# A change to a kernel

A Trainium2 kernel in raw Bass. Each change is traced through the code before it is run; then its result is given, and at the end why.

## The inputs

From the reference program:

~~~python
D_MODEL = 1024
BATCH = 1
SEQ = 1024
DEPTH = 1
DEC_BATCH = 8
DEC_SEQ = 4
PAST_LEN = 4096
PAGE_SIZE = 128
HEAD_DIM = 64
N_HEADS_A = 8
N_KV_A = 4
GQA_GROUP = N_HEADS_A // N_KV_A
N_HEADS_B = 8
DILATED_BRANCHES = ((128, 1), (512, 4), (2048, 16))
MAX_WINDOW = 2048
Q_BLOCK = 128
D_FF = 2816
CONV_W = 3
PLE_DIM = 256
RMS_EPS = 1e-6
NEG_INF = -1e30
ATTN_SCALE = HEAD_DIM ** -0.5
WIDTH_A_Q = N_HEADS_A * HEAD_DIM
WIDTH_A_KV = N_KV_A * HEAD_DIM
WIDTH_B = N_HEADS_B * HEAD_DIM
D_MIX = WIDTH_A_Q + WIDTH_B
D_IN = WIDTH_A_Q + 2 * WIDTH_A_KV + N_HEADS_A + 3 * WIDTH_B
SPLIT_POINTS = (WIDTH_A_Q,
                WIDTH_A_Q + WIDTH_A_KV,
                WIDTH_A_Q + 2 * WIDTH_A_KV,
                WIDTH_A_Q + 2 * WIDTH_A_KV + N_HEADS_A,
                WIDTH_A_Q + 2 * WIDTH_A_KV + N_HEADS_A + WIDTH_B,
                WIDTH_A_Q + 2 * WIDTH_A_KV + N_HEADS_A + 2 * WIDTH_B)
kernel_name = 'hymba_fox_dilated_convffn_step'
def setup_inputs(seed: int = 0) -> dict:
    key = jax.random.key(seed)
    ks = iter(jax.random.split(key, 40))
    nrm = lambda shape, scale: scale * jax.random.normal(next(ks), shape, jnp.float32)
    gain = lambda: 1.0 + nrm((DEPTH, D_MODEL), 0.1)
    n_pages = PAST_LEN // PAGE_SIZE
    n_pool = (DEC_BATCH * n_pages * 5) // 4
    win_len = min(MAX_WINDOW, PAST_LEN)
    perm = jax.random.permutation(next(ks), n_pool)
    page_table = perm[:DEC_BATCH * n_pages].reshape(DEC_BATCH, n_pages).astype(jnp.int32)
    return {
        'x_prompt': nrm((BATCH, SEQ, D_MODEL), 1.0),
        'x_sample': nrm((DEC_BATCH, DEC_SEQ, D_MODEL), 1.0),
        'p_prompt': nrm((DEPTH, BATCH, SEQ, PLE_DIM), 1.0),
        'p_sample': nrm((DEPTH, DEC_BATCH, DEC_SEQ, PLE_DIM), 1.0),
        'cache_fox_k': nrm((DEPTH, n_pool, PAGE_SIZE, N_KV_A, HEAD_DIM), 1.0),
        'cache_fox_v': nrm((DEPTH, n_pool, PAGE_SIZE, N_KV_A, HEAD_DIM), 1.0),
        'cache_fox_logf': jax.nn.log_sigmoid(2.5 + nrm((DEPTH, n_pool, PAGE_SIZE, N_HEADS_A), 1.0)),
        'cache_win_k': nrm((DEPTH, DEC_BATCH, win_len, N_HEADS_B, HEAD_DIM), 1.0),
        'cache_win_v': nrm((DEPTH, DEC_BATCH, win_len, N_HEADS_B, HEAD_DIM), 1.0),
        'state_conv': nrm((DEPTH, DEC_BATCH, CONV_W - 1, 2 * D_FF), 1.0),
        'page_table': page_table,
        'g_attn_pre': gain(),
        'w_in': nrm((DEPTH, D_MODEL, D_IN), D_MODEL ** -0.5),
        'b_forget': jax.random.uniform(next(ks), (DEPTH, N_HEADS_A), jnp.float32, 1.0, 4.0),
        'w_out': nrm((DEPTH, D_MIX, D_MODEL), D_MIX ** -0.5),
        'g_attn_post': gain(),
        'g_ffn_pre': gain(),
        'w_up': nrm((DEPTH, D_MODEL, 2 * D_FF), D_MODEL ** -0.5),
        'conv_w': nrm((DEPTH, CONV_W, 2 * D_FF), CONV_W ** -0.5),
        'conv_b': nrm((DEPTH, 2 * D_FF), 0.01),
        'w_down': nrm((DEPTH, D_FF, D_MODEL), D_FF ** -0.5),
        'g_ffn_post': gain(),
        'g_ple': gain(),
        'w_ple_gate': nrm((DEPTH, D_MODEL, D_MODEL), D_MODEL ** -0.5),
        'w_ple': nrm((DEPTH, PLE_DIM, D_MODEL), PLE_DIM ** -0.5),
    }
def setup_inputs(seed=0):
    import zlib
    import numpy as np
    out = dict(_drawn_inputs(seed))
    spreads = {}
    factors = {'conv_b': 7.087, 'g_ple': 4.817}
    for name, (base, spread) in spreads.items():
        noise = np.random.default_rng([zlib.crc32(name.encode()), seed]).standard_normal(out[name].shape)
        drawn = base * np.exp(spread * noise) if base else spread * noise
        out[name] = __import__('jax').numpy.asarray(drawn.astype(out[name].dtype))
    for name, factor in factors.items():
        out[name] = (out[name] * factor).astype(out[name].dtype)
    return out
~~~

## The kernel

This version passes the check below. Parts that the changes do not touch are left out, as marked.

~~~python
import numpy as np
import concourse.bass as bass
from concourse import mybir
from contextlib import ExitStack
F32 = mybir.dt.float32
F32R = mybir.dt.float32r
BF16 = mybir.dt.bfloat16
I32 = mybir.dt.int32
ALU = mybir.AluOpType
ACT = mybir.ActivationFunctionType
AX = mybir.AxisListType
ds = bass.ds
D_MODEL = 1024
SEQ = 1024
DEC_BATCH = 8
DEC_SEQ = 4
PAST_LEN = 4096
PAGE = 128
HEAD = 64
HEADS_A = 8
KV_A = 4
GROUP_A = HEADS_A // KV_A
HEADS_B = 8
# ... lines 24 to 27 left out
SCALE = HEAD ** -0.5
NEG = -1e30
N_PAGES = PAST_LEN // PAGE
P = 128
N_NEW = DEC_BATCH * DEC_SEQ
TOK = SEQ + N_NEW
KT = D_MODEL // P
TILES = [(t * P, P) for t in range(SEQ // P)] + [(SEQ, N_NEW)]
NT = len(TILES)
NPT = SEQ // P
CH = 512
LOGF_COL = 2 * CH
CHUNK_COLS = [0, CH, LOGF_COL + HEADS_A, LOGF_COL + HEADS_A + CH, LOGF_COL + HEADS_A + 2 * CH]
NC = len(CHUNK_COLS)
# ... lines 42 to 47 stand in the diff
    with ExitStack() as ctx:
        sb = lambda n, s, t=F32: ctx.enter_context(nc.sbuf_tensor(n, s, t))
        pb = lambda n, s, t=F32: ctx.enter_context(nc.psum_tensor(n, s, t))
        sem = lambda n: nc.alloc_semaphore(n)
        x_in = sb("p_x_in", [P, 2, D_MODEL])
        gain = sb("p_gain", [P, D_MODEL])
# ... lines 54 to 85 left out
        normed = sem("p_normed")
# ... lines 87 to 103 left out
        def evacuated(eng, c, t):
            if t % 2 == 0:
                eng.wait_ge(z_act, len(act_tiles) * c + t // 2 + 1)
            else:
                eng.wait_ge(z_dve, len(dve_tiles) * c + t // 2 + 1)
# ... lines 109 to 127 left out
        with nc.Block() as block:
            @block.sync
            def _(sp):
                def load_x(t):
                    t0, n = TILES[t]
                    if t >= 2:
                        sp.wait_ge(normed, t - 1)
# ... lines 135 to 150 left out
                for c in range(NC):
                    for t in range(NT):
# ... lines 153 to 155 left out
                        for c0, cols, rows in destinations(c, t):
                            sp.dma_start(rows, z_out[:TILES[t][1], t % 3, c0:c0 + cols]).then_inc(stored[t % 3], 16)
# ... lines 158 to 174 left out
            def _(act):
# ... lines 176 to 186 left out
                def square_tile(t):
                    n = TILES[t][1]
                    act.wait_ge(x_loaded[t % 2], 16 * (t // 2 + 1))
                    nc.scalar.activation(square[:n, :], x_in[:n, t % 2, :], ACT.Square,
                                         accum_out=mean_sq[:n, t:t + 1]).then_inc(squared, 1)
# ... lines 192 to 223 left out
            def _(dve):
# ... lines 225 to 279 left out
                bias = b_f[:, None, :].broadcast_to([P, NT, HEADS_A])
# ... lines 281 to 290 left out
            def _(pe):
                def transpose_tile(t):
                    n = TILES[t][1]
                    pe.wait_ge(normed, t + 1)
# ... lines 295 to 323 left out
def build_tables(nc, d, sh):
    with ExitStack() as ctx:
        sb = lambda n, s, t=F32: ctx.enter_context(nc.sbuf_tensor(n, s, t))
        sem = lambda n: nc.alloc_semaphore(n)
# ... lines 328 to 341 left out
        with nc.Block() as block:
            @block.gpsimd
            def _(pool):
                nc.gpsimd.iota(dist_i[:, :], pattern=[[-1, SEQ]], base=SEQ - P, channel_multiplier=1).then_inc(pool_step, 1)
                nc.gpsimd.memset(sh["ones"][:, :], 1.0).then_inc(pool_step, 1)
                nc.gpsimd.memset(sh["ident_bf"][:, :], 0.0).then_inc(pool_step, 1)
                nc.gpsimd.memset(sh["mask_bf"][:, :], 0.0).then_inc(pool_step, 1)
# ... lines 349 to 356 left out
            def _(pe):
# ... lines 358 to 360 left out
                nc.tensor.matmul(p_totals[:, :, :], sh["ones"][:, :], lf, start=True, stop=True).then_inc(sums_ready, 1)
            @block.vector
            def _(dve):
                steps = [0]
                def chained(ins):
                    steps[0] += 1
                    ins.then_inc(dve_step, 1)
                    dve.wait_ge(dve_step, steps[0])
                dve.wait_ge(pool_step, 1)
                chained(nc.vector.tensor_copy(sh["dist"][:, :], dist_i[:, :]))
                chained(nc.vector.tensor_scalar(count[:, :], sh["dist"][:, :], 128.0, None, ALU.is_le))
                for n, reach in ((3, 512.0), (15, 2048.0)):
                    chained(nc.vector.tensor_scalar(bits_i[:, :], dist_i[:, :], n, None, ALU.bitwise_and))
                    chained(nc.vector.tensor_scalar(near[:, :], bits_i[:, :], 0.0, None, ALU.is_equal))
                    chained(nc.vector.scalar_tensor_tensor(out=term[:, :], in0=sh["dist"][:, :], scalar=reach,
                                                           in1=near[:, :], op0=ALU.is_le, op1=ALU.mult))
                    chained(nc.vector.tensor_tensor(count[:, :], count[:, :], term[:, :], ALU.add))
                chained(nc.vector.scalar_tensor_tensor(out=count[:, :], in0=sh["dist"][:, :], scalar=0.0,
                                                       in1=count[:, :], op0=ALU.is_ge, op1=ALU.mult))
                chained(nc.vector.tensor_scalar(near[:, :], count[:, :], 1.0, None, ALU.max))
                dve.wait_ge(act_step, 1)
                chained(nc.vector.tensor_scalar(term[:, :], count[:, :], 0.0, NEG, ALU.is_equal, ALU.mult))
                chained(nc.vector.tensor_tensor(sh["log_count"][:, :], near[:, :], term[:, :], ALU.add))
                for h in range(HEADS_B):
                    last = nc.vector.memset(sh["neg_slope"][:, h:h + 1], -2.0 ** (-8.0 * (h + 1) / HEADS_B))
# ... lines 386 to 391 left out
                chained(nc.vector.tensor_tensor_scan(flat(sums), flat(carry), flat(totals), 0.0, ALU.mult, ALU.add))
                chained(nc.vector.tensor_tensor(totals[:, :, :], totals[:, :, :], sums[:, :, :], ALU.subtract))
                chained(nc.vector.tensor_tensor(sh["neg_c"][:, :, :], totals[:, :, :], p_within[:, :, :], ALU.subtract))
            @block.scalar
            def _(act):
                act.wait_ge(dve_step, 12)
                nc.scalar.activation(near[:, :], near[:, :], ACT.Ln).then_inc(act_step, 1)
def prompt_attention(nc, d, sh, kind):
    NK = 1 if kind == "A" else 2
# ... lines 401 to 406 stand in the diff
        n_ = kind.lower() + "_"
        sb = lambda n, s, t=F32: ctx.enter_context(nc.sbuf_tensor(n_ + n, s, t))
        pb = lambda n, s, t=F32: ctx.enter_context(nc.psum_tensor(n_ + n, s, t))
# ... lines 410 to 424 stand in the diff
        denom = sb("denom", [P, 4])
        recip = sb("recip", [P, 4])
# ... lines 427 to 475 stand in the diff
                kv = ("fk_p", "fv_p") if kind == "A" else ("wk_p", "wv_p")
                for i in range(PAIRS):
                    if i >= 1:
                        sp.wait_ge(high_ready, 2 * i)
                        sp.wait_ge(low_ready, 2 * i)
                    sp.dma_start(q_raw[:, :, :, :].rearrange("p t h e -> p t (h e)"),
                                 d["q_scratch"][0:SEQ, col0 + i * P:col0 + (i + 1) * P]
                                 .rearrange("(t p) e -> p t e", p=P)).then_inc(q_loaded, 16)
# ... lines 484 to 668 stand in the diff
    SEQS = DEC_BATCH // GROUPS
    RUNS = GROUPS * HEADS_A * SEQS
    with ExitStack() as ctx:
        sb = lambda n, s, t=F32: ctx.enter_context(nc.sbuf_tensor("c_" + n, s, t))
        pb = lambda n, s, t=F32: ctx.enter_context(nc.psum_tensor("c_" + n, s, t))
        sem = lambda n: nc.alloc_semaphore("c_" + n)
# ... lines 675 to 688 left out
        dist = sb("dist", [P, WIN_ROWS, HEADS_B, DEC_SEQ])
# ... lines 690 to 700 left out
        with nc.Block() as block:
# ... lines 702 to 775 left out
            def _(dve):
                steps = [0]
                def chained(ins):
                    steps[0] += 1
                    ins.then_inc(dve_step, 1)
# ... lines 781 to 841 left out
def sample_attention(nc, d, sh, kind):
    A = kind == "A"
    ROWS = N_PAGES // 2 if A else WIN_ROWS
    KEYSETS = N_PAGES if A else WIN_ROWS
    PAIRS = KV_A // 2 if A else HEADS_B // 2
    G = GROUP_A if A else 1
    QC = 2 * G * DEC_SEQ
    QN = PAIRS * QC
    KW = PAIRS * P
    HALVES = KW // HALF
    col0 = 0 if A else CH
    TURNS = DEC_BATCH // 2
    with ExitStack() as ctx:
        n_ = "d" + kind.lower() + "_"
        sb = lambda n, s, t=F32: ctx.enter_context(nc.sbuf_tensor(n_ + n, s, t))
        pb = lambda n, s, t=F32: ctx.enter_context(nc.psum_tensor(n_ + n, s, t))
        sem = lambda n: nc.alloc_semaphore(n_ + n)
        K_RING = ROWS if A else 2 * ROWS
        k_in = sb("k_in", [P, K_RING, CH])
        v_in = sb("v_in", [P, 2, KEYSETS, HALVES, HALF + 1])
        k_t = sb("k_t", [P, 2, CH])
# ... lines 863 to 869 left out
        probs = sb("probs", [P, 2, KEYSETS + 1, QN])
        part_max = sb("part_max", [P, 2, QN])
        all_max = sb("all_max", [P, 2, QN])
        recip = sb("recip", [QN, 2, HALVES])
        out_all = sb("out_all", [QN, DEC_BATCH, HALVES, HALF])
        p_scores = pb("p_scores", [P, 2, KEYSETS * QN if A else CH])
        p_turn = pb("p_turn", [P, 2, CH])
# ... lines 877 to 879 left out
        BATCH = ROWS // 4 if A else ROWS
        k_loaded = [sem(f"k_loaded{s}") for s in range(K_RING // BATCH)]
        v_loaded = [sem(f"v_loaded{s}") for s in range(2)]
        set_pe, set_dve = sem("set_pe"), sem("set_dve")
        turned = sem("turned")
        turn_act, turn_dve = sem("turn_act"), sem("turn_dve")
        scored = sem("scored")
        biased = sem("biased")
# ... lines 888 to 890 left out
        exped = sem("exped")
        ones_ready = sem("ones_ready")
        weighed = sem("weighed")
        recip_ready = sem("recip_ready")
        out_ready = sem("out_ready")
        spare = sem("spare")
# ... lines 897 to 901 left out
        def load_pages(eng, i, b, cache):
            keys = cache == "cache_fox_k"
            for r0 in range(0, ROWS, BATCH):
# ... lines 905 to 914 left out
                for e in range(2 * BATCH):
                    row, half = n + e // 2, e % 2
                    dst = k_in[:, row % K_RING, half * KW:(half + 1) * KW] if keys else v_in[:, b, row % ROWS * 2 + half, 0, 0:HALF]
                    done = k_loaded[n % K_RING // BATCH] if keys else v_loaded[b]
                    src = d[cache][0].rearrange("n s h e -> n s (h e)")[ds(ids[e], 1)].rearrange("o s e -> (o s) e")
                    eng.dma_start(dst, src).then_inc(done, 16)
        def load_window(eng, i, b, cache):
# ... lines 922 to 927 left out
            src = d[cache][0].rearrange("b s h e -> b s (h e)")[ds(2 * i + b, 1)].rearrange("o s e -> (o s) e")
# ... lines 929 to 944 left out
        with nc.Block() as block:
            @block.sync
            def _(sp):
# ... lines 948 to 963 left out
                for h in range(QN // DEC_SEQ):
                    f, c0 = divmod(h // G * HEAD, HALF)
# ... lines 966 to 987 left out
            def _(pe):
# ... lines 989 to 1001 left out
                with pe.Fori(0, TURNS) as i:
                    def turn(n):
                        b, r = divmod(n, ROWS)
                        if r % BATCH == 0:
                            uses = 2 * ROWS // K_RING
                            pe.wait_ge(k_loaded[n % K_RING // BATCH], K_LOADS * (uses * i + n // K_RING + 1))
                        pe.wait_ge(turn_act if n % 2 == 0 else turn_dve, ROWS * i + n // 2 + 1)
                        for j in range(4):
                            last = nc.tensor.transpose(p_turn[:, n % 2, j * P:(j + 1) * P],
                                                       k_in[:, n % K_RING, j * P:(j + 1) * P], sh["ident"][:, :])
                        last.then_inc(turned, 1)
                    def score(n):
                        b, r = divmod(n, ROWS)
                        pe.wait_ge(turn_act if n % 2 == 0 else turn_dve, ROWS * i + n // 2 + 2)
                        for j in range(4):
                            pair, keys = block_of(r, j)
                            c0 = keys * QN + pair * QC
                            nc.tensor.matmul(p_scores[:, b, c0:c0 + QC], k_t[:, n % 2, j * P:(j + 1) * P],
                                             q_blocks[:, ds(2 * i + b, 1), pair, :], start=True, stop=True)
# ... lines 1021 to 1046 left out
            def _(act):
                act.sem_inc(turn_act, 1)
                with act.Fori(0, TURNS) as i:
                    def evacuate(n):
                        act.wait_ge(turned, K_RING + 2 * ROWS * i + n + 1)
                        nc.scalar.copy(k_t[:, n % 2, :], p_turn[:, n % 2, :]).then_inc(turn_act, 1)
                    def exp(b):
                        act.wait_ge(shifted, 2 * i + b + 1)
                        act.wait_ge(weighed, 2 * i + b + 1)
                        nc.scalar.activation(probs[:, b], logits[:, b], ACT.Exp).then_inc(exped, 1)
# ... lines 1057 to 1063 left out
            def _(dve):
# ... lines 1065 to 1071 left out
                copies = 0
                for kv in range(2 * PAIRS):
                    pair, kh = divmod(kv, 2)
                    for g in range(G):
                        tile, row = (kv, g * HEAD) if A else (pair, kh * HEAD)
                        src = p_turn[row:row + HEAD, 0, tile * N_NEW:(tile + 1) * N_NEW]\
# ... lines 1078 to 1086 left out
                    def evacuate(n):
                        dve.wait_ge(turned, K_RING + 2 * ROWS * i + n + 1)
                        nc.vector.tensor_copy(k_t[:, n % 2, :], p_turn[:, n % 2, :]).then_inc(turn_dve, 1)
# ... lines 1090 to 1114 left out
                    def normalise(b):
                        dve.wait_ge(weighed, 2 + 2 * i + b + 1)
                        for f, p_out in enumerate(p_outs):
                            last = nc.vector.reciprocal(recip[:, b, f:f + 1], p_out[:QN, b, 64 + HALF:64 + HALF + 1])
                        last.then_inc(recip_ready, 1)
                        dve.wait_ge(recip_ready, 2 * i + b + 1)
                        for f, p_out in enumerate(p_outs):
                            last = nc.vector.tensor_scalar(
                                out_all[:, ds(2 * i + b, 1), f, :].rearrange("p o e -> p (o e)"),
                                p_out[:QN, b, 64:64 + HALF], recip[:, b, f:f + 1], None, ALU.mult)
                        last.then_inc(out_ready, 1)
# ... lines 1126 to 1148 left out
        sb = lambda n, s, t=F32: ctx.enter_context(nc.sbuf_tensor("o_" + n, s, t))
        pb = lambda n, s, t=F32: ctx.enter_context(nc.psum_tensor("o_" + n, s, t))
        sem = lambda n: nc.alloc_semaphore("o_" + n)
# ... lines 1152 to 1162 left out
        p_turn = pb("p_turn", [P, 2, D_MODEL])
# ... lines 1164 to 1169 left out
        turned, turn_read = sem("turned"), sem("turn_read")
# ... lines 1171 to 1245 left out
                        nc.tensor.transpose(p_sum[:, 0:4 * KT], gains_in[:, :], sh["ident"][:4 * KT, :4 * KT])
# ... lines 1247 to 1256 left out
                    nc.tensor.matmul(p_sum[:, 0:PIECE], sh["ones"][:, :], sum_sq[:, q, :],
                                     start=True, stop=True).then_inc(sum_done, 1)
# ... lines 1259 to 1310 left out
                    nc.vector.tensor_tensor(mix_lo[:, k, :], sh["rows_t"][:, k, :], mix_hi[:, k, :].bitcast(F32),
                                            ALU.subtract).then_inc(mix_lo_ready, 1)
# ... lines 1313 to 1336 left out
        sb = lambda n, s, t=F32: ctx.enter_context(nc.sbuf_tensor("f_" + n, s, t))
        pb = lambda n, s, t=F32: ctx.enter_context(nc.psum_tensor("f_" + n, s, t))
        sem = lambda n: nc.alloc_semaphore("f_" + n)
# ... lines 1340 to 1352 left out
        before = sb("before", [P, UT, 2 + STATE])
# ... lines 1354 to 1357 left out
        p_turn = pb("p_turn", [P, CH])
# ... lines 1359 to 1378 left out
        turned, turn_read, cleared = sem("turned"), sem("turn_read"), sem("cleared")
        spare = sem("spare")
# ... lines 1381 to 1496 left out
                    nc.tensor.matmul(p_sum[:, 0:PIECE], sh["ones"][:, :], sum_sq[:, :], start=True, stop=True)\
# ... lines 1498 to 1647 left out
                def normalise(p):
                    def low(k):
                        dve.wait_ge(xn_hi_ready, KT * p + k + 1)
                        nc.vector.tensor_tensor(xn_lo[:, k, :], xn[:, k % 2, :], xn_hi[:, k, :].bitcast(F32),
                                                ALU.subtract).then_inc(xn_lo_ready, 1)
                    for k in range(KT):
                        if k >= 2:
                            dve.wait_ge(xn_lo_ready, KT * p + k - 1)
                        nc.vector.scalar_tensor_tensor(out=xn[:, k % 2, :], in0=x_t[:, k, p * PIECE:(p + 1) * PIECE],
                                                       scalar=gains[:, 1, k:k + 1], in1=rstd[:, :],
                                                       op0=ALU.mult, op1=ALU.mult).then_inc(xn_ready, 1)
                        if k >= 1:
                            low(k - 1)
                    low(KT - 1)
# ... lines 1662 to 1733 left out
        sb = lambda n, s, t=F32: ctx.enter_context(nc.sbuf_tensor("g_" + n, s, t))
        pb = lambda n, s, t=F32: ctx.enter_context(nc.psum_tensor("g_" + n, s, t))
        sem = lambda n: nc.alloc_semaphore("g_" + n)
# ... lines 1737 to 1760 left out
        turned, out_act, out_dve = sem("turned"), sem("out_act"), sem("out_dve")
# ... lines 1762 to 1817 left out
                    nc.tensor.matmul(p_sum[:, 0:PIECE], sh["ones"][:, :], sum_sq[:, q, :], start=True, stop=True)\
# ... lines 1819 to 1942 left out
        sh = tensors(ctx, {"ident": ([P, P],), "ones": ([P, P],), "logf": ([P, NT, HEADS_A],)})
        first = nc.snapshot_sems()
        norm_and_project(nc, d, sh)
        sh |= tensors(ctx, {"rows_t": ([P, KT, TOK],), "gains": ([P, 4, KT],), "taps": ([P, 4, UT],), "eps": ([P, 1],)})
# ... lines 1947 to 1951 left out
                sh |= tensors(prompt, {"dist": ([P, SEQ],), "log_count": ([P, SEQ],), "neg_c": ([P, HEADS_A, NPT],)})
# ... lines 1953 to 2018 left out
~~~

## The check

Each version is built for the chip and then run in the instruction-level simulator with its race detector on. The run must end, and the outputs must be finite and agree with the reference within bounds. A version can fail by a data race, a semaphore race, a deadlock, NaN or inf, wrong values, a read of memory that it has not written, or a refusal by the build. The simulator fills memory that was never written with NaN and refuses most reads of bytes that still belong to an earlier tile.

## Change 1, to the kernel above

~~~diff
--- before.py
+++ after.py
@@ -42,6 +42,7 @@
 DENSE_ROWS = 4
 WIN_ROWS = DENSE_ROWS + (WINDOW - DENSE_ROWS * P) // (P * 16 // DEC_SEQ)
 HALF = 2 * P
+QB_ORDER = [4, 0, 5, 1, 6, 2, 7, 3]
 RMAX = bass.bass_isa.ReduceOp.max
 RADD = bass.bass_isa.ReduceOp.add
 def norm_and_project(nc, d, sh):
@@ -401,6 +402,9 @@
     KW = NK * HEAD
     PAIRS = 4
     UNITS = 2 * NPT
+    ALL = PAIRS * UNITS
+    ORDER = QB_ORDER
+    COPIES = 2 // NK
     TILE0 = 0 if kind == "A" else CH // P
     col0 = 0 if kind == "A" else CH
     with ExitStack() as ctx:
@@ -410,15 +414,15 @@
         sem = lambda n: nc.alloc_semaphore(n_ + n)
         q_raw = sb("q_raw", [P, NPT, 2, HEAD])
         k_raw = sb("k_raw", [P, NPT, NK, HEAD])
-        v_raw = sb("v_raw", [P, NPT, 2 * HEAD])
+        v_raw = sb("v_raw", [P, 2, NPT, 2 * HEAD])
         q_parts = sb("q_parts", [P, NPT, 2, 2, HEAD])
         k_high = sb("k_high", [P, NPT, NK, 2, HEAD])
         k_low = sb("k_low", [P, NPT, NK, 2, HEAD])
-        diag = sb("diag", [P, 2, NPT, P])
-        q_t = sb("q_t", [P, 2, SEQ], F32R)
-        kh_t = sb("kh_t", [P, NK, SEQ], F32R)
-        kl_t = sb("kl_t", [P, NK, SEQ], F32R)
-        bias = sb("bias", [P, 2, SEQ])
+        diag = sb("diag", [P, 2, NPT, P]) if kind == "A" else None
+        q_t = sb("q_t", [P, 2, 2, SEQ], F32R)
+        kh_t = sb("kh_t", [P, 2, NK, SEQ], F32R)
+        kl_t = sb("kl_t", [P, 2, NK, SEQ], F32R)
+        bias = sb("bias", [P, 2, 2, SEQ])
         probs = sb("probs", [P, 4, SEQ])
         probs_t = sb("probs_t", [P, 2, NPT, 2, P])
         neg_max = sb("neg_max", [P, 4])
@@ -427,49 +431,62 @@
         p_scores = pb("p_scores", [P, 2, SEQ])
         p_turn = pb("p_turn", [P, 2, CH])
         p_out = pb("p_out", [P, 2, CH])
-        q_loaded, k_loaded = sem("q_loaded"), sem("k_loaded")
-        v_loaded = sem("v_loaded")
-        high_ready, low_ready, diag_ready = sem("high_ready"), sem("low_ready"), sem("diag_ready")
+        q_loaded, k_loaded, v_loaded = sem("q_loaded"), sem("k_loaded"), sem("v_loaded")
+        high_ready, low_ready = sem("high_ready"), sem("low_ready")
+        diag_ready = sem("diag_ready")
         turned = sem("turned")
         turn_act, turn_dve = sem("turn_act"), sem("turn_dve")
-        scored = sem("scored")
-        biased = sem("biased")
-        exped = sem("exped")
+        scored, biased, exped = sem("scored"), sem("biased"), sem("exped")
         summed = sem("summed")
         normed = sem("normed")
         weighed = sem("weighed")
         out_read = sem("out_read")
-        bias_ready = sem("bias_ready")
-        spare = sem("spare")
         stack_events = [("q", h, half) for h in range(2) for half in range(2)]
         stack_events += [(part, h, half) for part in ("kh", "kl") for h in range(NK) for half in range(2)]
         if kind == "A":
             stack_events += [("bias", h, half) for h in range(2) for half in range(2)]
-        units = [(h, qb) for qb in range(NPT) for h in range(2)]
-        groups = []
-        for u, (h, qb) in enumerate(units):
+        NS = len(stack_events)
+        def unit(u):
+            i, v = divmod(u, UNITS)
+            return i, v % 2, ORDER[v // 2], u // 2
+        events, step_events, stack_end = [], [], {}
+        STACK_STEPS = (3, 3, 4, 5, 5, 6, 7, 7, 8, 9, 10, 11)
+        for s in stack_events:
+            events.append((0,) + s)
+        stack_end[0] = len(events) - 1
+        for u in range(ALL):
+            i, h, qb, _ = unit(u)
+            mine = []
             for b0 in range(0, qb + 1, 4):
-                groups.append((u, b0, min(4, qb + 1 - b0)))
-        NS, NG = len(stack_events), len(groups)
-        NE = NS + NG
-        assert NS % 2 == 0 and NE % 2 == 0
-        groups_of = lambda u: [g for g, x in enumerate(groups) if x[0] == u]
-        def wait_turned(eng, i, e):
-            eng.wait_ge(turned, NE * i + e + 1)
-        def stack_evacuate(eng, i, e, copy):
-            what, h, half = stack_events[e]
-            to = {"q": q_t, "kh": kh_t, "kl": kl_t, "bias": bias}[what]
-            wait_turned(eng, i, e)
-            copy(to[:, h, half * CH:(half + 1) * CH], p_turn[:, e % 2, :])\
-                .then_inc(turn_act if e % 2 == 0 else turn_dve, 1)
-        def probs_evacuate(eng, i, g, copy):
-            e = NS + g
-            u, b0, nb = groups[g]
-            h, qb = units[u]
-            wait_turned(eng, i, e)
-            eng.wait_ge(weighed, NPT * i + qb + 1)
-            copy(probs_t[:, qb % 2, b0:b0 + nb, h, :], p_turn[:, e % 2, 0:nb * P].rearrange("p (b q) -> p b q", q=P))\
-                .then_inc(turn_act if e % 2 == 0 else turn_dve, 1)
+                mine.append(len(events))
+                events.append((u, b0, min(4, qb + 1 - b0)))
+            for s, step in enumerate(STACK_STEPS):
+                if i + 1 < PAIRS and step == u % UNITS:
+                    mine.append(len(events))
+                    events.append((i + 1,) + stack_events[s])
+                    stack_end[i + 1] = len(events) - 1
+            step_events.append(mine)
+        assert NS == len(STACK_STEPS)
+        groups_of = lambda u: [e for e in step_events[u] if len(events[e]) == 3]
+        def wait_read(eng, e):
+            eng.wait_ge(turn_act if e % 2 == 0 else turn_dve, e // 2 + 1)
+        def wait_stacks(eng, i):
+            wait_read(eng, stack_end[i])
+            wait_read(eng, stack_end[i] - 1)
+        def evacuate(eng, e, copy):
+            eng.wait_ge(turned, e + 1)
+            if len(events[e]) == 3:
+                u, b0, nb = events[e]
+                _, h, _, block = unit(u)
+                if block >= 2:
+                    eng.wait_ge(weighed, block - 1)
+                ins = copy(probs_t[:, block % 2, b0:b0 + nb, h, :],
+                           p_turn[:, e % 2, 0:nb * P].rearrange("p (b q) -> p b q", q=P))
+            else:
+                i, what, h, half = events[e]
+                to = {"q": q_t, "kh": kh_t, "kl": kl_t, "bias": bias}[what]
+                ins = copy(to[:, i % 2, h, half * CH:(half + 1) * CH], p_turn[:, e % 2, :])
+            ins.then_inc(turn_act if e % 2 == 0 else turn_dve, 1)
         with nc.Block() as block:
             @block.sync
             def _(sp):
@@ -484,185 +501,210 @@
                     sp.dma_start(k_raw[:, :, :, :].rearrange("p t h e -> p t (h e)"),
                                  d[kv[0]][:, i * KW:(i + 1) * KW].rearrange("(t p) e -> p t e", p=P))\
                         .then_inc(k_loaded, 16)
-                    copies = 2 // NK
                     if i >= 1:
-                        sp.wait_ge(v_loaded, 16 * copies * i)
-                        sp.wait_ge(weighed, 2 + NPT * i)
-                    for c in range(copies):
-                        sp.dma_start(v_raw[:, :, c * KW:(c + 1) * KW],
+                        sp.wait_ge(v_loaded, 16 * COPIES * i)
+                    if i >= 2:
+                        sp.wait_ge(weighed, NPT * (i - 1))
+                    for c in range(COPIES):
+                        sp.dma_start(v_raw[:, i % 2, :, c * KW:(c + 1) * KW],
                                      d[kv[1]][:, i * KW:(i + 1) * KW].rearrange("(t p) e -> p t e", p=P))\
                             .then_inc(v_loaded, 16)
             @block.scalar
             def _(act):
-                act.sem_inc(turn_act, 1)
-                act.sem_inc(out_read, 2)
-                with act.Fori(0, PAIRS) as i:
-                    act.wait_ge(q_loaded, 16 * i + 16)
-                    act.wait_ge(scored, UNITS * i + 1)
+                def split_q(i):
+                    act.wait_ge(q_loaded, 16 * (i + 1))
+                    if i >= 1:
+                        act.wait_ge(turned, stack_end[i - 1] + 1)
                     nc.scalar.activation(q_parts[:, :, :, 0, :].bitcast(F32R), q_raw[:, :, :, :], ACT.Copy, scale=SCALE)\
                         .then_inc(high_ready, 1)
-                    act.wait_ge(k_loaded, 16 * i + 16)
+                def split_k(i):
+                    act.wait_ge(k_loaded, 16 * (i + 1))
                     for t in range(2):
                         ins = nc.scalar.activation(k_high[:, :, :, t, :].bitcast(F32R), k_raw[:, :, :, :], ACT.Copy)
                     ins.then_inc(high_ready, 1)
-                    for e in range(0, NS, 2):
-                        stack_evacuate(act, i, e, nc.scalar.copy)
-                    def exp_unit(u):
-                        n = (units[u][1] + 1) * P
-                        act.wait_ge(biased, 2 + UNITS * i + u + 1)
-                        nc.scalar.activation(probs[:, u % 4, 0:n], probs[:, u % 4, 0:n], ACT.Exp,
-                                             bias=neg_max[:, u % 4:u % 4 + 1], scale=-1.0,
-                                             accum_out=denom[:, u % 4:u % 4 + 1]).then_inc(exped, 1)
-                    def read_out(qb):
-                        act.wait_ge(weighed, 2 + NPT * i + qb + 1)
-                        for h in range(2):
-                            part = slice(h * HEAD, (h + 1) * HEAD)
-                            ins = nc.scalar.activation(
-                                sh["rows_t"][part, ds(TILE0 + i, 1), qb * P:(qb + 1) * P].rearrange("p o q -> p (o q)"),
-                                p_out[part, qb % 2, h * P:(h + 1) * P], ACT.Copy)
-                        ins.then_inc(out_read, 1)
-                    for u in range(UNITS):
-                        exp_unit(u)
-                        if u >= 2:
-                            for g in groups_of(u - 2):
-                                if (NS + g) % 2 == 0:
-                                    probs_evacuate(act, i, g, nc.scalar.copy)
-                        if u >= 4 and u % 2 == 1:
-                            read_out((u - 5) // 2)
-                    for u in (UNITS, UNITS + 1):
-                        for g in groups_of(u - 2):
-                            if (NS + g) % 2 == 0:
-                                probs_evacuate(act, i, g, nc.scalar.copy)
-                    read_out(NPT - 2)
-                    read_out(NPT - 1)
+                def exp(u):
+                    n = (unit(u)[2] + 1) * P
+                    act.wait_ge(biased, u + 1)
+                    nc.scalar.activation(probs[:, u % 4, 0:n], probs[:, u % 4, 0:n], ACT.Exp,
+                                         bias=neg_max[:, u % 4:u % 4 + 1], scale=-1.0,
+                                         accum_out=denom[:, u % 4:u % 4 + 1]).then_inc(exped, 1)
+                def read_out(n):
+                    i, _, qb, _ = unit(2 * n)
+                    act.wait_ge(weighed, n + 1)
+                    for h in range(2):
+                        part = slice(h * HEAD, (h + 1) * HEAD)
+                        ins = nc.scalar.activation(sh["rows_t"][part, TILE0 + i, qb * P:(qb + 1) * P],
+                                                   p_out[part, n % 2, h * P:(h + 1) * P], ACT.Copy)
+                    ins.then_inc(out_read, 1)
+                split_q(0)
+                split_k(0)
+                for e in range(0, NS, 2):
+                    evacuate(act, e, nc.scalar.copy)
+                for u in range(ALL + 2):
+                    if u < ALL:
+                        exp(u)
+                        i, v = divmod(u, UNITS)
+                        if v == 0 and i + 1 < PAIRS:
+                            split_q(i + 1)
+                        if v == 1 and i + 1 < PAIRS:
+                            split_k(i + 1)
+                    if u >= 2:
+                        for e in step_events[u - 2]:
+                            if e % 2 == 0:
+                                evacuate(act, e, nc.scalar.copy)
+                    if u >= 5 and u % 2 == 1:
+                        read_out((u - 5) // 2)
+                for n in range((ALL + 1 - 5) // 2 + 1, ALL // 2):
+                    read_out(n)
             @block.vector
             def _(dve):
-                dve.sem_inc(turn_dve, 1)
-                dve.sem_inc(biased, 2)
-                with dve.Fori(0, PAIRS) as i:
+                def split_q(i):
                     dve.wait_ge(high_ready, 2 * i + 1)
                     nc.vector.scalar_tensor_tensor(out=q_parts[:, :, :, 1, :].bitcast(F32R), in0=q_raw[:, :, :, :],
                                                    scalar=SCALE, in1=q_parts[:, :, :, 0, :], op0=ALU.mult,
                                                    op1=ALU.subtract).then_inc(low_ready, 1)
+                def split_k(i):
                     dve.wait_ge(high_ready, 2 * i + 2)
                     for t in range(2):
                         ins = nc.vector.tensor_tensor(k_low[:, :, :, t, :].bitcast(F32R), k_raw[:, :, :, :],
                                                       k_high[:, :, :, t, :], ALU.subtract)
                     ins.then_inc(low_ready, 1)
-                    for h in range(2):
-                        if kind == "A":
-                            ins = nc.vector.tensor_tensor(
-                                diag[:, h], sh["ident"][:, None, :].broadcast_to([P, NPT, P]),
-                                sh["neg_c"][:, ds(2 * i + h, 1), :].rearrange("p o t -> p (o t)")[:, :, None]
-                                .broadcast_to([P, NPT, P]), ALU.mult)
-                        else:
-                            ins = nc.vector.scalar_tensor_tensor(
-                                out=bias[:, h, :], in0=sh["dist"][:, :], scalar=sh["neg_slope"][:, ds(2 * i + h, 1)],
-                                in1=sh["log_count"][:, :], op0=ALU.mult, op1=ALU.add)
+                def make_bias(i, h):
+                    if kind == "A":
+                        ins = nc.vector.tensor_tensor(
+                            diag[:, h], sh["ident"][:, None, :].broadcast_to([P, NPT, P]),
+                            sh["neg_c"][:, 2 * i + h, :][:, :, None].broadcast_to([P, NPT, P]), ALU.mult)
+                    else:
+                        ins = nc.vector.scalar_tensor_tensor(
+                            out=bias[:, i % 2, h, :], in0=sh["dist"][:, :],
+                            scalar=sh["neg_slope"][:, 2 * i + h:2 * i + h + 1],
+                            in1=sh["log_count"][:, :], op0=ALU.mult, op1=ALU.add)
                     ins.then_inc(diag_ready, 1)
-                    for e in range(1, NS, 2):
-                        stack_evacuate(dve, i, e, nc.vector.tensor_copy)
-                    def bias_unit(u):
-                        h, qb = units[u]
-                        n = (qb + 1) * P
-                        b0 = 0 if kind == "A" else SEQ - n
-                        if u >= 4:
-                            dve.wait_ge(turned, NE * i + NS + groups_of(u - 4)[-1] + 1)
-                        dve.wait_ge(scored, UNITS * i + u + 2)
-                        dve.sem_inc(spare, 1)
-                        nc.vector.tensor_tensor_reduce(out=probs[:, u % 4, 0:n], in0=p_scores[:, u % 2, 0:n],
-                                                       in1=bias[:, h, b0:b0 + n], scale=-1.0, scalar=3e38,
-                                                       op0=ALU.add, op1=ALU.min,
-                                                       accum_out=neg_max[:, u % 4:u % 4 + 1]).then_inc(biased, 1)
-                    dve.wait_ge(turn_act, 1 + NE // 2 * i + NS // 2)
-                    dve.wait_ge(turn_dve, 1 + NE // 2 * i + NS // 2)
-                    dve.wait_ge(diag_ready, i + 1)
-                    dve.sem_inc(spare, 1)
-                    for u in range(UNITS + 2):
-                        if u < UNITS:
-                            bias_unit(u)
-                        if 1 <= u <= UNITS:
-                            dve.wait_ge(exped, UNITS * i + u)
-                            nc.vector.reciprocal(recip[:, (u - 1) % 4:(u - 1) % 4 + 1],
-                                                 denom[:, (u - 1) % 4:(u - 1) % 4 + 1]).then_inc(summed, 1)
-                            n = (units[u - 1][1] + 1) * P
-                            dve.wait_ge(summed, UNITS * i + u)
-                            nc.vector.tensor_scalar(probs[:, (u - 1) % 4, 0:n], probs[:, (u - 1) % 4, 0:n],
-                                                    recip[:, (u - 1) % 4:(u - 1) % 4 + 1], None, ALU.mult)\
-                                .then_inc(normed, 1)
-                        if u >= 2:
-                            for g in groups_of(u - 2):
-                                if (NS + g) % 2 == 1:
-                                    probs_evacuate(dve, i, g, nc.vector.tensor_copy)
+                def bias_unit(u):
+                    i, h, qb, _ = unit(u)
+                    n = (qb + 1) * P
+                    b0 = 0 if kind == "A" else SEQ - n
+                    if u % UNITS == 0:
+                        wait_stacks(dve, i)
+                        dve.wait_ge(diag_ready, 2 * (i + 1))
+                    if u >= 4:
+                        dve.wait_ge(turned, groups_of(u - 4)[-1] + 1)
+                    dve.wait_ge(scored, u + 1)
+                    nc.vector.tensor_tensor_reduce(out=probs[:, u % 4, 0:n], in0=p_scores[:, u % 2, 0:n],
+                                                   in1=bias[:, i % 2, h, b0:b0 + n], scale=-1.0, scalar=3e38,
+                                                   op0=ALU.add, op1=ALU.min,
+                                                   accum_out=neg_max[:, u % 4:u % 4 + 1]).then_inc(biased, 1)
+                def normalise(u):
+                    n = (unit(u)[2] + 1) * P
+                    dve.wait_ge(exped, u + 1)
+                    nc.vector.reciprocal(recip[:, u % 4:u % 4 + 1], denom[:, u % 4:u % 4 + 1]).then_inc(summed, 1)
+                    dve.wait_ge(summed, u + 1)
+                    nc.vector.tensor_scalar(probs[:, u % 4, 0:n], probs[:, u % 4, 0:n], recip[:, u % 4:u % 4 + 1],
+                                            None, ALU.mult).then_inc(normed, 1)
+                split_q(0)
+                split_k(0)
+                make_bias(0, 0)
+                make_bias(0, 1)
+                for e in range(1, NS, 2):
+                    evacuate(dve, e, nc.vector.tensor_copy)
+                for u in range(ALL + 2):
+                    i, v = divmod(u, UNITS)
+                    if u < ALL:
+                        bias_unit(u)
+                    if 1 <= u <= ALL:
+                        normalise(u - 1)
+                    if i + 1 < PAIRS:
+                        if v == 1:
+                            split_q(i + 1)
+                        if v == 2:
+                            split_k(i + 1)
+                        if v in (4, 6):
+                            if v == 4 and kind == "A":
+                                dve.wait_ge(turned, stack_end[i] + 1)
+                            make_bias(i + 1, (v - 4) // 2)
+                    if u >= 2:
+                        for e in step_events[u - 2]:
+                            if e % 2 == 1:
+                                evacuate(dve, e, nc.vector.tensor_copy)
             @block.tensor
             def _(pe):
-                pe.sem_inc(scored, 1)
-                pe.sem_inc(weighed, 2)
-                def wait_bank(i, e):
-                    pe.wait_ge(turn_act if e % 2 == 0 else turn_dve, NE // 2 * i + e // 2 + 1)
-                with pe.Fori(0, PAIRS) as i:
-                    for e, (what, h, half) in enumerate(stack_events):
-                        wait_bank(i, e)
-                        if what == "bias":
-                            pe.wait_ge(diag_ready, i + 1)
-                            nc.tensor.matmul(p_turn[:, e % 2, :], sh["ones"][:, :],
-                                             diag[:, h, half * 4:(half + 1) * 4, :].rearrange("p t m -> p (t m)"),
-                                             start=True, stop=True).then_inc(turned, 1)
-                            continue
-                        pe.wait_ge(low_ready, 2 * i + (1 if what == "q" else 2))
-                        src = {"q": q_parts, "kh": k_high, "kl": k_low}[what]
-                        for j in range(4):
+                def stack(e):
+                    i, what, h, half = events[e]
+                    if e >= 2:
+                        wait_read(pe, e - 2)
+                    if what == "bias":
+                        pe.wait_ge(diag_ready, 2 * i + h + 1)
+                        nc.tensor.matmul(p_turn[:, e % 2, :], sh["ones"][:, :],
+                                         diag[:, h, half * 4:(half + 1) * 4, :].rearrange("p t m -> p (t m)"),
+                                         start=True, stop=True).then_inc(turned, 1)
+                        return
+                    pe.wait_ge(low_ready, 2 * i + (1 if what == "q" else 2))
+                    src = {"q": q_parts, "kh": k_high, "kl": k_low}[what]
+                    for j in range(4):
+                        last = nc.tensor.transpose(p_turn[:, e % 2, j * P:(j + 1) * P],
+                                                   src[:, half * 4 + j, h].rearrange("p s e -> p (s e)"),
+                                                   sh["ident"][:, :])
+                    last.then_inc(turned, 1)
+                def score(u):
+                    i, h, qb, _ = unit(u)
+                    n = (qb + 1) * P
+                    if u % UNITS == 0:
+                        wait_stacks(pe, i)
+                    if u >= 2:
+                        pe.wait_ge(biased, u - 1)
+                    for c0 in range(0, n, CH):
+                        c1 = min(n, c0 + CH)
+                        masked = kind == "A" and c1 == n
+                        for part, k_t in enumerate((kh_t, kl_t)):
+                            last = nc.tensor.matmul(p_scores[:, u % 2, c0:c1], q_t[:, i % 2, h, qb * P:(qb + 1) * P],
+                                                    k_t[:, i % 2, h % NK, c0:c1], start=(part == 0),
+                                                    stop=(part == 1 and not masked))
+                        if masked:
+                            last = nc.tensor.matmul(p_scores[:, u % 2, n - P:n], sh["ident_bf"][:, :],
+                                                    sh["mask_bf"][:, :], start=False, stop=True)
+                    last.then_inc(scored, 1)
+                def turn(u):
+                    pe.wait_ge(normed, u + 1)
+                    for e in groups_of(u):
+                        _, b0, nb = events[e]
+                        if e >= 2:
+                            wait_read(pe, e - 2)
+                        for j in range(nb):
                             last = nc.tensor.transpose(p_turn[:, e % 2, j * P:(j + 1) * P],
-                                                       src[:, half * 4 + j, h].rearrange("p s e -> p (s e)"),
+                                                       probs[:, u % 4, (b0 + j) * P:(b0 + j + 1) * P],
                                                        sh["ident"][:, :])
                         last.then_inc(turned, 1)
-                    pe.wait_ge(turn_act, 1 + NE // 2 * i + NS // 2)
-                    pe.wait_ge(turn_dve, 1 + NE // 2 * i + NS // 2)
-                    pe.wait_ge(v_loaded, 16 * (2 // NK) * (i + 1))
-                    def score(u):
-                        h, qb = units[u]
-                        n = (qb + 1) * P
-                        pe.wait_ge(biased, UNITS * i + u + 1)
-                        for c0 in range(0, n, CH):
-                            c1 = min(n, c0 + CH)
-                            masked = kind == "A" and c1 == n
-                            for part, k_t in enumerate((kh_t, kl_t)):
-                                last = nc.tensor.matmul(p_scores[:, u % 2, c0:c1], q_t[:, h, qb * P:(qb + 1) * P],
-                                                        k_t[:, h % NK, c0:c1], start=(part == 0),
-                                                        stop=(part == 1 and not masked))
-                            if masked:
-                                last = nc.tensor.matmul(p_scores[:, u % 2, n - P:n], sh["ident_bf"][:, :],
-                                                        sh["mask_bf"][:, :], start=False, stop=True)
-                        last.then_inc(scored, 1)
-                    def turn(u):
-                        pe.wait_ge(normed, UNITS * i + u + 1)
-                        for g in groups_of(u):
-                            _, b0, nb = groups[g]
-                            wait_bank(i, NS + g)
-                            for j in range(nb):
-                                last = nc.tensor.transpose(p_turn[:, (NS + g) % 2, j * P:(j + 1) * P],
-                                                           probs[:, u % 4, (b0 + j) * P:(b0 + j + 1) * P],
-                                                           sh["ident"][:, :])
-                            last.then_inc(turned, 1)
-                    def weigh(qb):
-                        pe.wait_ge(out_read, NPT * i + qb + 1)
-                        for g in groups_of(2 * qb) + groups_of(2 * qb + 1):
-                            e = NS + g
-                            pe.wait_ge(turn_act if e % 2 == 0 else turn_dve, NE // 2 * i + e // 2 + 2)
-                        for b in range(qb + 1):
-                            last = nc.tensor.matmul(p_out[:, qb % 2, 0:2 * P],
-                                                    v_raw[:, b, :], probs_t[:, qb % 2, b, :, :],
-                                                    start=(b == 0), stop=(b == qb))
-                        last.then_inc(weighed, 1)
-                    score(0)
-                    score(1)
-                    for u in range(UNITS):
-                        if u + 2 < UNITS:
-                            score(u + 2)
-                        turn(u)
-                        if u >= 2 and u % 2 == 0:
-                            weigh(u // 2 - 1)
-                    weigh(NPT - 1)
+                def weigh(n, half):
+                    i, _, qb, _ = unit(2 * n)
+                    blocks = range(qb + 1)
+                    if half == 0:
+                        if n % NPT == 0:
+                            pe.wait_ge(v_loaded, 16 * COPIES * (i + 1))
+                        if n >= 2:
+                            pe.wait_ge(out_read, n - 1)
+                        for e in groups_of(2 * n) + groups_of(2 * n + 1):
+                            wait_read(pe, e)
+                    for b in blocks[:qb // 2 + 1] if half == 0 else blocks[qb // 2 + 1:]:
+                        last = nc.tensor.matmul(p_out[:, n % 2, 0:2 * P], v_raw[:, i % 2, b, :],
+                                                probs_t[:, n % 2, b, :, :], start=(b == 0), stop=(b == qb))
+                        if b == qb:
+                            last.then_inc(weighed, 1)
+                for e in range(NS):
+                    stack(e)
+                score(0)
+                score(1)
+                for u in range(ALL):
+                    if u + 2 < ALL:
+                        score(u + 2)
+                    if u >= 3:
+                        weigh((u - 3) // 2, (u - 3) % 2)
+                    turn(u)
+                    for e in step_events[u]:
+                        if len(events[e]) == 4:
+                            stack(e)
+                weigh(ALL // 2 - 2, 1)
+                weigh(ALL // 2 - 1, 0)
+                weigh(ALL // 2 - 1, 1)
 def sample_tables(nc, d, sh):
     POOL_ROWS = d["cache_fox_logf"].shape[1]
     GROUPS = DEC_BATCH * N_PAGES // P
~~~

### Trace

1. Hunks in order.
 - Constants: `QB_ORDER` is added, then `ALL` = 4·16 = 64·2 = 128 is to be checked, `ORDER`, and `COPIES` (2 for A, 1 for B).
 - Buffers: `v_raw`, `q_t`, `kh_t`, `kl_t` and `bias` gain a pair-parity dimension. `diag` exists for A only.
 - Semaphores: `bias_ready` and `spare` go, and all seed increments go.
 - Schedule: one global list `events` over four pairs, with the stacks of pair i+1 interleaved into pair i.
 - sync: the `v_raw` reload waits change.
 - scalar, vector and tensor: `Fori` becomes unrolled Python, and `weigh` is split into halves.

2. Counts. `UNITS` = 2·8 = 16 and `PAIRS` = 4, so `ALL = PAIRS * UNITS` is 64, not the 128 written in step 1. `ALL // 2` is 32 query blocks. `NS` is 12 for A (4 q, 2 kh, 2 kl, 4 bias) and 12 for B (4+4+4), matching the twelve `STACK_STEPS`. Groups per pair: blocks 0 to 3 have one and 4 to 7 have two, 12 per head, 24 in all. Events total 4·36 = 144.

3. Space. For B, bytes per partition: raws 4096+4096+8192, `q_parts` 8192, `k_high` and `k_low` 16384, `q_t`, `kh_t`, `kl_t` and `bias` 4·16384, `probs` and `probs_t` 32768: 139264. A gives 120832. The printed shared tensors (`rows_t` 33792, `dist` and `log_count` 8192, small ones) bring B to about 184 KB, against about 208 KiB usable by the Trainium skill's SBUF page. Some shared lines are left out. PSUM stays at 4+2+2 = 8 banks.

4. Does PE issue events in list order? `stack(e)` runs for 0..11, then each trip does `turn(u)` over `groups_of(u)`, then the length-4 entries of `step_events[u]`. The list appends groups, then stacks, per u, so it is the same order. Scalar takes even e and vector odd e, ascending. `wait_read` for e asks `e // 2 + 1`, exactly the count after that event's evacuation. Bank `e % 2` is rewritten only after `wait_read(pe, e - 2)`, so no bank is shared by two engines.

5. Can four events in one step stall? Trip 7 has block `ORDER[3]` = 1: one group and stacks s=6,7, three events. The third waits for the first, evacuated in trip 9 of scalar or vector. That trip needs `exp(9)`, `bias_unit(9)`, `score(9)`; the last was issued at PE trip 7 before `turn(7)`. Vector's `normalise(8)` needs `exp(8)`, available likewise. In trip 9 scalar evacuates before `read_out(2)`, whose second weigh half is at PE trip 8. No cycle.

6. `probs_t` reuse. A group of block k waits `weighed, block - 1`, so block k−2 is finished; its second half is issued at PE trip 2k, before `turn(2k)`. The block counter runs on across pairs, so slot `n % 2` keeps its meaning. First trips: u=3 gives `weigh(0,0)`, u=4 `weigh(0,1)`, u=5 `weigh(1,0)`.

7. Halves of `weigh`. With qb=4: blocks 0..2 then 3..4, `start` only at b=0, increment at b=4. With qb=0 the first half holds b=0 and increments; the second half is empty and touches nothing. Between halves, matmuls go to `p_scores` and `p_turn`, other banks, so the `first_mm` clearing described in the Trainium skill's PSUM page cannot reach the open group. Before bank n%2 is restarted, `out_read, n - 1` covers n−2.

8. Tail. The scalar loop runs to u=65: `read_out((65-5)//2)` = 30; afterwards range(31, 32) gives 31. PE's loop ends at u=63 with `weigh(30,0)`, followed by (30,1), (31,0), (31,1). Evacuations of step 63 occur at u=65, and `weigh(31,0)` waits for them. Everything is covered once.

9. `q_parts` reuse. `split_q(i+1)` at v=0 waits `turned, stack_end[i] + 1`, so all stack reads of pair i are done; `split_k` follows on the same queue. Vector's low parts wait on `high_ready`, which is behind that wait. PE takes q at step 3 after `low_ready` 2(i+1)+1 (vector trip 1) and kh at step 5 or later after 2(i+1)+2 (vector trip 2). The orders agree.

10. Double-buffered operands. Pair i+1's evacuations into `q_t[:, (i+1) % 2]` start at trip 5 of pair i. The last reader is `score(16i−1)`; vector waited on it through `scored`, and scalar through `biased`. `bias` for A is the same: the reader is vector, and scalar's `exp` waited on `biased`. For B, `make_bias` writes at trips 4 and 6 on vector, long after `exped` proved the old readers finished.

11. Are pair i+1's operands ready? `stack_end` falls at step 11, evacuated at trip 13. `score(16(i+1))` is at PE trip 14 and waits both parities; `bias_unit` does likewise and adds `diag_ready, 2 * (i + 1)`. `diag` for A is rewritten at v=4 after `turned, stack_end[i] + 1`; the bias stacks at steps 8..11 ask 2i+h+1.

12. `probs` slots. `bias_unit(u)` waits for the last group of u−4 to be turned, which implies `normed`, hence `recip` and `denom` of that slot are free. `score(u)` waits `biased, u - 1`, clearing `p_scores[u % 2]`. The removed seeds of `biased` (+2), `turn_act` and `turn_dve` (+1) and `out_read` (+2) are matched by the guards `u >= 2`, `e >= 2` and `n >= 2`.

13. Loads. q and k reload after both splits of the previous pair. `v_raw[:, i % 2]` for i=2 waits `weighed` 8, reached at PE trip 18; q and k of pair 3 queue behind it and are needed at trip 32. v for i=3 waits 16, around trip 34, and is needed at trip 51. `v_loaded` has only one pair's loads in flight, and PE waits for the full `16 * COPIES * (i + 1)`, as the Trainium skill's DMA page requires.

14. The old `dve.sem_inc(spare, 1)` before `tensor_tensor_reduce` is gone. It ordered nothing that any printed line waits on. The Trainium skill does not say why it stood there; this is a residual doubt about the build only.

15. Values. Reordering the query blocks changes neither key range n, mask, `b0` nor the output columns, all taken from qb. No fault was met. The riskiest new access is the evacuation of pair i+1's stacks while pair i runs, closed by `wait_stacks` and the parity index. The forecast is a pass, with unseen space and builder rules as the remaining risk.

Verdict before the run: it passes the check (chance of passing: 82 in 100).

### Result

The version passed the check.

## Why change 1 passed

A near version deadlocked:

~~~text
DeadlockException: Deadlock detected!
simulate(): machine quiescent with 11 timeline(s) still parked — deadlock:
  Core 0: PE waits for DVE, DVE waits for PE.
  The program has branches, so an instruction said to be still to come may never run.
  Core 0: PE is stuck at I-3353 (EventSemaphore, just before kernel.py:644): a_turn_dve (Sem142) is 9 and must be >= 10. DVE I-2605 (TensorCopy, kernel.py:483) would add 1, but DVE is stuck at it; 62 more instructions would add to it.
[cut]
~~~

From that version to this one:

~~~diff
--- before.py
+++ after.py
@@ -451,5 +451,5 @@
             return i, v % 2, ORDER[v // 2], u // 2
         events, step_events, stack_end = [], [], {}
-        FIRST_STACK = 3
+        STACK_STEPS = (3, 3, 4, 5, 5, 6, 7, 7, 8, 9, 10, 11)
         for s in stack_events:
             events.append((0,) + s)
@@ -461,11 +461,11 @@
                 mine.append(len(events))
                 events.append((u, b0, min(4, qb + 1 - b0)))
-            s = u % UNITS - FIRST_STACK
-            if i + 1 < PAIRS and 0 <= s < NS:
-                mine.append(len(events))
-                events.append((i + 1,) + stack_events[s])
-                stack_end[i + 1] = len(events) - 1
+            for s, step in enumerate(STACK_STEPS):
+                if i + 1 < PAIRS and step == u % UNITS:
+                    mine.append(len(events))
+                    events.append((i + 1,) + stack_events[s])
+                    stack_end[i + 1] = len(events) - 1
             step_events.append(mine)
-        assert FIRST_STACK + NS < UNITS
+        assert NS == len(STACK_STEPS)
         groups_of = lambda u: [e for e in step_events[u] if len(events[e]) == 3]
         def wait_read(eng, e):
@@ -697,10 +697,10 @@
                     if u + 2 < ALL:
                         score(u + 2)
+                    if u >= 3:
+                        weigh((u - 3) // 2, (u - 3) % 2)
                     turn(u)
                     for e in step_events[u]:
                         if len(events[e]) == 4:
                             stack(e)
-                    if u >= 3:
-                        weigh((u - 3) // 2, (u - 3) % 2)
                 weigh(ALL // 2 - 2, 1)
                 weigh(ALL // 2 - 1, 0)
~~~

The easiest place to break is trip 4 in the tensor queue. A probability group of block 2 is evacuated only after `eng.wait_ge(weighed, block - 1)`, that is `weighed` 1, which comes from `weigh(0, 1)` at trip 4. This version issues that half before `turn(u)` and the stacks.

The near version issued it after them. Its events number 12 to 15 for trips 0 and 1, 16 for trip 2, group 17 and stack 18 for trip 3, then groups 19, 20 and stack 21 for trip 4. Stack 21 waits for event 19, so `turn_dve` 10. Event 19 waits on the vector queue for `weighed` 1, which stands behind stack 21 on the tensor queue. The message shows exactly that: PE wants `a_turn_dve` 10, it is 9, and DVE is stuck at the TensorCopy that would add 1.

The other lines close a later cycle (not run): the near version's stack 11 fell at trip 14, after `score(16)`, whose `wait_stacks` needs it evacuated. `STACK_STEPS` now ends at 11. The rule comes from the code: on one queue, an instruction parked on a wait holds back the increment standing behind it.

On a chip. No chip run of this version is shown, and a pass in the simulator leaves that open.

The trace in hindsight. Step 6 decided it: block k−2's second half "is issued at PE trip 2k, before `turn(2k)`"; for k = 2 this is `weigh(0, 1)` at trip 4. Step 11 closed the other cycle, with `stack_end` at step 11 ahead of the score at trip 14.

Step 1 is false: "64·2 = 128"; `ALL` is 4·16 = 64, as step 2 corrects.

Step 5 asks about four events but traces trip 7, with three. Trip 5 has four: two groups of block 5 and stacks 3 and 4. It closes the same way.

The build and run settle the space sum of step 3, partly resting on left-out lines, and the removal of `spare` in step 14, for this checker only.

To carry over. When work of the next round is interleaved into one in-order queue with shared banks, check for each wait that the increments it depends on, through the other engines too, stand earlier in that queue. Number the events of the first trip that reuses a slot and of the trip where the next round's first use comes.
